# A change to a kernel

A Trainium2 kernel in raw Bass. Each change is traced through the code before it is run; then its result is given, and at the end why.

## The inputs

From the reference program:

~~~python
D_MODEL = 1024
BATCH = 1
SEQ = 1024
DEPTH = 1
N_FOX_HEADS = 8
FOX_HEAD_DIM = 64
FOX_WIDTH = N_FOX_HEADS * FOX_HEAD_DIM
N_DIFF_HEADS = 4
DIFF_QK_DIM = 64
DIFF_V_DIM = 2 * DIFF_QK_DIM
DIFF_QK_WIDTH = N_DIFF_HEADS * 2 * DIFF_QK_DIM
DIFF_WIDTH = N_DIFF_HEADS * DIFF_V_DIM
MIX_WIDTH = FOX_WIDTH + DIFF_WIDTH
IN_SIZES = (FOX_WIDTH, FOX_WIDTH, FOX_WIDTH, N_FOX_HEADS,
            DIFF_QK_WIDTH, DIFF_QK_WIDTH, DIFF_WIDTH)
IN_WIDTH = sum(IN_SIZES)
IN_SPLITS = tuple(int(v) for v in np.cumsum(IN_SIZES)[:-1])
ROPE_THETA = 500000.0
ROPE_DIM = DIFF_QK_DIM // 4
D_FF = 2816
FFN_RESIDUAL_WEIGHT = 0.5
Q_BLOCK = 128
RMS_EPS = 1e-6
DEPTH_2 = 2
CHUNK = 64
N_META = 16
EPS = 1e-6
N_EVEN = (DEPTH_2 + 1) // 2
N_ODD = DEPTH_2 // 2
CONV_W = 4
LRU_WIDTH = D_MODEL
LRU_BLOCKS = 4
LRU_BLOCK = LRU_WIDTH // LRU_BLOCKS
RG_LRU_C = 8.0
SSD_WIDTH = D_MODEL
SSD_HEAD_DIM = 64
SSD_HEADS = SSD_WIDTH // SSD_HEAD_DIM
SSD_GROUPS = 2
SSD_HPG = SSD_HEADS // SSD_GROUPS
def setup_inputs(seed=0):
    out = dict(first_inputs(seed))
    for name, value in second_inputs(seed + 1).items():
        if name != "x":
            out[name + "_2"] = value
    return out
def setup_inputs(seed=0):
    import zlib
    import numpy as np
    out = dict(_drawn_inputs(seed))
    spreads = {}
    factors = {'ffn1_post_g': 3.858,
     'mix_post_g': 3.456,
     'fox_forget_b': 8.0,
     'diff_lambda_q1': 8.0,
     'diff_subln_g': 4.391,
     'ffn2_pre_g': 5.502,
     'ffn2_post_g': 7.944,
     'lru_b_a_2': 8.0,
     'lru_b_x_2': 5.633,
     'ssd_d_2': 4.597,
     'ssd_norm_2': 2.852,
     'odd_norm_2': 3.24}
    for name, (base, spread) in spreads.items():
        noise = np.random.default_rng([zlib.crc32(name.encode()), seed]).standard_normal(out[name].shape)
        drawn = base * np.exp(spread * noise) if base else spread * noise
        out[name] = __import__('jax').numpy.asarray(drawn.astype(out[name].dtype))
    for name, factor in factors.items():
        out[name] = (out[name] * factor).astype(out[name].dtype)
    return out
~~~

## The kernel

This version passes the check below. Parts that the changes do not touch are left out, as marked.

~~~python
import math
import concourse.bass as bass
from concourse import mybir
import numpy as np
STOP = "all"
MARKS = []
D = 1024
T1 = 1024
META = 16
T2 = T1 + META
FF = 2816
EPS = 1e-6
NEG = -1e30
FFN_CHUNKS = [(0, 512), (512, 1024)]
# ... lines 15 to 28 left out
UNIT_AT = {name: n for n, name in enumerate(UNITS)}
VEC = {}
# ... lines 31 to 42 left out
class Prog:
# ... lines 44 to 47 left out
        self.waited = {}
        self.dman = {}
    def wait(self, eng, toks):
        for t in toks:
            if t is None:
                continue
            if isinstance(t, list):
                self.wait(eng, t)
                continue
            sem, v = t
            if self.waited.get((eng, sem), 0) < v:
                self.waited[(eng, sem)] = v
                self.q[eng].append(("wait", sem, v))
    def do(self, eng, fn, *toks):
        self.wait(eng, toks)
# ... lines 63 to 65 left out
    def act(self, fn, *toks):
        return self.do("act", fn, *toks)
    def dve(self, fn, *toks):
        return self.do("dve", fn, *toks)
    def pool(self, fn, *toks):
        return self.do("pool", fn, *toks)
    def act_raw(self, fn):
        self.q["act"].append(("ins", fn, None, 0))
    def pe(self, fns, *toks):
        self.wait("pe", toks)
        for fn in fns[:-1]:
            self.q["pe"].append(("ins", fn, None, 0))
        self.n["pe"] += 1
        self.q["pe"].append(("ins", fns[-1], "pe", 1))
        return ("pe", self.n["pe"])
    def dma(self, eng, sem, fn, *toks):
        self.wait(eng, toks)
        self.dman[sem] = self.dman.get(sem, 0) + 16
        self.q[eng].append(("ins", fn, sem, 16))
        return (sem, self.dman[sem])
class Weights:
    NRAW, NSPL = 2, 3
    def __init__(self, P, order, dram, raw, hi, lo, COPY, SUB):
        self.P, self.order, self.dram = P, order, dram
# ... lines 90 to 93 left out
        self.loaded, self.parted, self.free = {}, {}, {}
    def _load(self, i):
        s = i % self.NRAW
        src = self.dram[UNIT_AT[self.order[i]]]
        dst = self.raw[s][:, :]
# ... lines 99 to 109 left out
    def get(self, name):
        i = len(self.asked)
        self.asked.append(name)
        if self.order is None:
            return i, self.hi[0], self.lo[0], []
        assert self.order[i] == name
        while self.nsplit <= min(i + 1, len(self.order) - 1):
            while self.nload <= min(self.nsplit + 1, len(self.order) - 1):
                if self.nload >= self.NRAW and (self.nload - self.NRAW) not in self.parted:
                    break
                self._load(self.nload)
                self.nload += 1
            self._split(self.nsplit)
            self.nsplit += 1
        while self.nload < len(self.order) and (self.nload - self.NRAW) in self.parted:
            self._load(self.nload)
            self.nload += 1
        return i, self.hi[i % self.NSPL], self.lo[i % self.NSPL], self.parted[i]
    def done(self, i, tok):
        self.free[i] = tok
def emit(nc, A, S, order):
    ALU = mybir.AluOpType
    ACT = mybir.ActivationFunctionType
    AX = mybir.AxisListType
    P = Prog()
    W = Weights(P, order, A["w"], S["raw"], S["whi"], S["wlo"], ACT.Copy, ALU.subtract)
    PS = S["ps"]
    bankfree = {b: [] for b in range(8)}
    RES, XH, XL = S["res"], S["xh"], S["xl"]
    TT = S["t"]
    vec, mat = S["vec"], S["mat"]
    def mark(name):
        if order is not None:
            MARKS.append((name, sum(1 for q in P.q["pe"] if q[0] == "ins")))
# ... lines 144 to 146 left out
    def m(name):
        if name in MATS2:
            i = MATS2.index(name)
            return S["mat2"][:, i * 128:(i + 1) * 128]
        i = MATS.index(name)
        return mat[:, i * 128:(i + 1) * 128]
    def bank(b, n=512, p0=0, p1=128):
        return PS[p0:p1, b * 512:b * 512 + n]
    def load(eng, sem, dst, src, *toks):
        return P.dma(eng, sem, lambda e: e.dma_start(dst, src), *toks)
# ... lines 157 to 160 left out
    tb = [P.dve(lambda e: e.tensor_copy(idb[:, :], m("ident")), tc),
          P.dve(lambda e: e.tensor_copy(cmb[:, :], TT[0][:, 0:128]), tc),
          P.dve(lambda e: e.tensor_copy(smb[:, :], TT[0][:, 128:256]), tc)][-1]
    def mm3(out, whi, wlo, xhi, xlo, first, last):
        return [lambda e: e.matmul(out, whi, xhi, start=first, stop=False),
                lambda e: e.matmul(out, wlo, xhi, start=False, stop=False),
                lambda e: e.matmul(out, whi, xlo, start=False, stop=last)]
    def group(b, n, parts, *toks):
        assert b not in statbusy
        P.wait("pe", [bankfree[b]])
        by = [t for t in toks if isinstance(t, KToks)]
        P.wait("pe", [t for t in toks if not isinstance(t, KToks)])
        for k, (wh, wl, xh, xl) in enumerate(parts):
            t = P.pe(mm3(bank(b, n), wh, wl, xh, xl, k == 0, k == len(parts) - 1),
                     *[q[k] for q in by])
        bankfree[b] = [t]
        tick(len(parts) // 2 + 1)
        return t
    def unit8(wh, wl, c0, c1, XHt=None, XLt=None, K=8):
        XHt, XLt = XHt or XH, XLt or XL
        return [(wh[:, k * 128:(k + 1) * 128], wl[:, k * 128:(k + 1) * 128],
                 XHt[:, k, c0:c1], XLt[:, k, c0:c1]) for k in range(K)]
    def act_(out, in_, func, **kw):
        return lambda e: e.activation(out, in_, func, **kw)
    def tt_(out, a, b, op):
        return lambda e: e.tensor_tensor(out, a, b, op)
    def ts_(out, a, s1, s2, op0, op1=ALU.bypass):
        return lambda e: e.tensor_scalar(out, a, s1, s2, op0, op1)
    def stt_(out, a, s1, b, op0, op1):
        return lambda e: e.scalar_tensor_tensor(out, a, s1, b, op0, op1)
    def cp_(out, a):
        return lambda e: e.tensor_copy(out, a)
    def mm_(out, lhsT, rhs, start=True, stop=True, skip=False):
        return lambda e: e.matmul(out, lhsT, rhs, start=start, stop=stop, skip_group_check=skip)
    def tr_(out, in_, n=128):
        return lambda e: e.transpose(out, in_, m("ident")[0:n, 0:n])
# ... lines 197 to 200 left out
    def stats(src, KT, c0, c1, srctoks, p, dim, factor, busy):
        n = c1 - c0
        bk, rs = 2 + p, 2 + 2 * p
        R, V = TT[rs][:, 0:n], TT[5][:, 0:n]
        busy.add(bk)
        for k in range(KT):
# ... lines 207 to 209 left out
            a = P.act(act_(SQ, src(k, c0, c1), ACT.Square), tfree[s], srctoks[k])
            g = P.pe([mm_(bank(bk, n), m("ones"), SQ, k == 0, k == KT - 1, True)],
                     a, bankfree[bk] if k == 0 else None, tc)
            tfree[s] = [g]
            yield
        d = P.dve(ts_(V, bank(bk, n), 1.0 / dim, EPS, ALU.mult, ALU.add), g, tfree[5])
        bankfree[bk] = [d]
        busy.discard(bk)
        a = P.act(act_(R, V, ACT.Ln), d, tfree[rs])
        a = P.act(act_(R, R, ACT.Exp, scale=-0.5), a)
        d = P.dve(tt_(V, R, V, ALU.mult), a)
        d = P.dve(stt_(V, V, -0.5 * factor, R, ALU.mult, ALU.mult), d)
        d = P.dve(stt_(R, V, 1.5 * factor, R, ALU.add, ALU.mult), d)
        tfree[5] = [d]
        tfree[rs] = [d]
        yield d
    sq_ = [0]
    tm_ = [0]
    statbusy = set()
    def tmp_slot(n):
        s = (3, 7)[tm_[0] % 2]
        tm_[0] += 1
        return s, TT[s][:, 0:n]
    def chain(p, dst, srctoks, post, pre, KT=8, dim=D, k0=0):
        rs = 2 + 2 * p
        if post is not None:
            acc, gname, factor, c0, c1 = post
            n = c1 - c0
            R = TT[rs][:, 0:n]
            for tr in stats(acc, KT, c0, c1, srctoks, p, D, factor, statbusy):
                yield
            ready = []
            for k in range(KT):
                s, tmp = tmp_slot(n)
# ... lines 244 to 250 stand in the diff
            srctoks = ready
        src, gname, c0, c1 = pre
        n = c1 - c0
        R = TT[rs][:, 0:n]
        for tr in stats(src, KT, c0, c1, srctoks, p, dim, 1.0, statbusy):
            yield
        for k in range(KT):
            s, tmp = tmp_slot(n)
            d = P.dve(stt_(tmp, src(k, c0, c1), v(gname, k0 + k), R, ALU.mult, ALU.mult), tr, tfree[s], tc)
            tfree[rs] = [d]
            xh, xl = XH[:, k0 + k, c0:c1], XL[:, k0 + k, c0:c1]
            a = P.act(act_(xh, tmp, ACT.Copy), d, xfree_[0])
            q = (P.dve if k % 2 else P.pool)(tt_(xl, tmp, xh, ALU.subtract), a, xfree_[0])
            tfree[s] = [q]
# ... lines 265 to 270 stand in the diff
    class Chains:
        def __init__(self, gens, outs, per=1):
            self.gens, self.outs, self.per = gens, outs, per
            self.steps = [0] * len(gens)
            self.over = [False] * len(gens)
            self.open = len(gens)
        def step(self, i):
            if i >= self.open or (i >= 2 and not self.over[i - 2]) or self.over[i]:
                return False
            try:
                next(self.gens[i])
                self.steps[i] += 1
            except StopIteration:
                self.over[i] = True
            return True
        def advance(self):
            for i in range(len(self.gens)):
                if not self.over[i]:
                    done = self.step(i)
                    if i + 1 < len(self.gens) and self.steps[i] > LAG:
                        self.step(i + 1)
                    return done
            return False
        def __getitem__(self, c):
            last = self.per * (c + 1) - 1
            while not self.over[last]:
                assert self.advance()
            out = KToks()
            for i in range(self.per * c, last + 1):
                out += self.outs[i]
            return out
        def all(self):
            return [self[c] for c in range(len(self.gens) // self.per)]
    background = []
    def tick(n=1):
        for _ in range(n):
            while background and all(background[0].over):
# ... lines 308 to 310 left out
    def chains(specs, xfree, per=1, **kw):
        xfree_[0] = xfree
        outs = [[] for _ in specs]
        gens = [chain(i % 2, outs[i], s[0], s[1], s[2], **dict(kw, **(s[3] if len(s) > 3 else {})))
                for i, s in enumerate(specs)]
        c = Chains(gens, outs, per)
        background.append(c)
        return c
    res_src = lambda k, a, b: RES[:, k, META + a:META + b]
    h_src = lambda k, a, b: RES[:, k, a:b]
    def ffn(f, xt, nxt):
        ACC, H_H, H_L = S["acc"], S["hh"], S["hl"]
        T = FFN_CHUNKS
        mark(f"ffn{f}")
# ... lines 325 to 328 left out
        def gate_up(j):
            ig, gh, gl, gt = W.get(f"G{f}.{j}")
            iu, uh, ul, ut = W.get(f"U{f}.{j}")
            s = j % 4
            for c, (c0, c1) in enumerate(T):
# ... lines 334 to 340 left out
                d1 = P.act(lambda e, ea=ea, g_=g_: e.activation(ea, g_, ACT.Silu), tg, tfree[ta])
                d2 = P.dve(lambda e, ea=ea, eb=eb, u_=u_: e.tensor_tensor(eb, u_, ea, ALU.mult),
# ... lines 343 to 348 left out
            W.done(ig, tg)
            W.done(iu, tu)
        def down_group(b, c, ft, un):
            iw, wh, wl, wt = un
            c0, c1 = T[c]
            pb = 4 + nb[0] % 4
            nb[0] += 1
            parts = []
            for k in range(2):
                o = k * 512 + ft % 4 * 128
                s = (2 * b + k) % 4
                parts.append((wh[:, o:o + 128], wl[:, o:o + 128], H_H[:, s, c0:c1], H_L[:, s, c0:c1]))
            t = group(pb, 512, parts, wt, hready[2 * b, c], hready[2 * b + 1, c])
            acc, pp = ACC[:, ft, c0:c1], bank(pb)
            d = P.dve(cp_(acc, pp) if b == 0 else tt_(acc, acc, pp, ALU.add), t)
            bankfree[pb] = [d]
            acctok[c][ft] = [d]
            return t
        def down(b):
            for h in range(2):
                un = W.get(f"D{f}.{b}.{h}")
# ... lines 370 to 372 left out
                W.done(un[0], t)
# ... lines 374 to 381 left out
        un = [W.get(f"D{f}.10.{h}") for h in range(2)]
        for ft in range(8):
            down_group(10, 0, ft, un[ft // 4])
        exp_ln_tables()
        mark("post")
        out = nxt(lambda k, a, b: ACC[:, k, a:b], f"ffn{f}_post_g", 0.5, acctok, [xdone])
        out.open = 1
        for ft in range(8):
            t = down_group(10, 1, ft, un[ft // 4])
            if ft == 3:
                W.done(un[0][0], t)
        W.done(un[1][0], t)
        out.open = len(out.gens)
        return out
    def to_first(gpre):
        def make(acc, gpost, factor, acctok, xfree):
            return chains([(acctok[c], (acc, gpost, factor, c0, c1), (res_src, gpre, c0, c1))
                           for c, (c0, c1) in enumerate(FFN_CHUNKS)], xfree)
        return make
    def to_second(acc, gpost, factor, acctok, xfree):
        return chains([(acctok[min(c, 1)], (acc, gpost, factor, max(c0 - META, 0), c1 - META),
                        (h_src, "even_norm_2", c0, c1)) for c, (c0, c1) in enumerate(CHUNKS)], xfree)
    def softplus(out, tmp, src, srctok, tmpfree, outfree):
        d = P.dve(ts_(tmp, src, 40.0, None, ALU.min), srctok, tmpfree)
        a = P.act(act_(tmp, tmp, ACT.Exp), d)
        a = P.act(act_(tmp, tmp, ACT.Ln, bias=1.0), a)
# ... lines 408 to 416 stand in the diff
        SUBG = LAM[:, 256:384]
        sm = lambda i, n=1: SM[:, i:i + n]
        d = []
        for i in range(2):
            q, k = LAM[:, 128 * i:128 * i + 64], LAM[:, 128 * i + 64:128 * i + 128]
            d1 = P.dve(lambda e, q=q, k=k, i=i: e.scalar_tensor_tensor(
                q, q, 1.0, k, ALU.mult, ALU.mult, accum_out=sm(i)), tlam)
            d.append(P.act(act_(sm(i), sm(i), ACT.Exp), d1))
        d1 = P.dve(tt_(sm(0), sm(0), sm(1), ALU.subtract), d)
        tnl = P.dve(ts_(sm(0), sm(0), 0.2, -1.0, ALU.add, ALU.mult), d1)
        tsg = P.dve(ts_(SUBG, SUBG, 0.8, None, ALU.mult), tlam)
        NLAM = sm(0)
        mark("mix")
        i24, wh, wl, wt = W.get("IN.24")
        tg = []
        for c, (c0, c1) in enumerate(T):
            tg.append(group(c, 512, unit8(wh, wl, c0, c1), wt, xt[c]))
        W.done(i24, tg[1])
        z8 = PT[0][0:8, 0:1024]
        e8 = PT[1][0:8, 0:1024]
        fb = v("fox_forget_b")[0:8, :]
        for c, (c0, c1) in enumerate(T):
            d = P.dve(ts_(z8[:, c0:c1], bank(c, 512, 0, 8), fb, -1.0, ALU.add, ALU.mult), tg[c], tc,
                      tfree[6], tfree[7])
            bankfree[c] = [d]
        d = softplus(z8, e8, z8, d, tfree[4] + tfree[5], None)
        dz = P.dve(lambda e: e.memset(e8, 0.0), d)
        dn = P.dve(lambda e: e.tensor_tensor_scan(NC8[0:8, :], z8, e8, 0.0, ALU.add, ALU.add), dz, d)
        CT = sm(64, 64)
        tct = P.pe([mm_(PS[:, 8 * b:8 * b + 8], NC8[0:8, 128 * b:128 * b + 128], m("ident")[0:8, 0:8])
                    for b in range(8)], dn, bankfree[0])
        dct = P.dve(cp_(CT, PS[:, 0:64]), tct)
# ... lines 449 to 510 stand in the diff
                bankfree[b0] = bankfree[b0 + 1] = [a]
            dr = P.dve(lambda e: e.reciprocal(ri, rs), a)
            return a, dr
        def stage_b(n, t, qb, i, ta):
            nk = 128 * (qb + 1)
            pb = n % 2
            fns = [tr_(PS[:, 2048 + 128 * k:2176 + 128 * k], PP[pb][:, 128 * k:128 * k + 128])
                   for k in range(qb + 1)]
            tp = P.pe(fns, ta, bankfree[4], bankfree[5], tc)
            pfree[pb] = [tp]
            s = n % 2
            dst, src = PT[s][:, 0:nk], PS[:, 2048:2048 + nk]
            te = P.act(act_(dst, src, ACT.Copy), tp, ptfree[s]) if n % 2 else \
                P.dve(cp_(dst, src), tp, ptfree[s])
            bankfree[4] = bankfree[5] = [te]
            return te
        def stage_c(n, t, qb, i, te, dr):
            s = n % 2
# ... lines 529 to 558 stand in the diff
                d = P.dve(tt_(z, y, y, ALU.mult), a)
# ... lines 560 to 576 stand in the diff
            for p in ready:
# ... lines 578 to 631 stand in the diff
        tfree[4] = tfree[5] = list(ptfree[1])
        if STOP == "ot":
# ... lines 634 to 640 stand in the diff
                x, xh, xl = OT[:, k, c0:c1], XH[:, k, c0:c1], XL[:, k, c0:c1]
                a = P.act(act_(xh, x, ACT.Copy), state["ot"], xdone)
                p = P.dve(tt_(xl, x, xh, ALU.subtract), a)
                toks.append([a, p])
        osplit = toks[-1]
        acctok = [[None] * 8, [None] * 8]
        S_acc = S["acc"]
        out = nxt(lambda k, a, b: S_acc[:, k, a:b], "mix_post_g", 1.0, acctok, None)
        out.open = 0
        mark("out")
        for f in range(8):
            iw, wh, wl, wt = W.get(f"OUT.{f}")
            for c, (c0, c1) in enumerate(T):
                b = (2 * f + c) % 8
                t = group(b, 512, unit8(wh, wl, c0, c1), wt, osplit)
                d = P.dve(cp_(S_acc[:, f, c0:c1], bank(b)), t, osplit)
                bankfree[b] = [d]
                acctok[c][f] = [d]
                if f == 7:
                    xfree_[0] = [t]
                    out.open = c + 1
            W.done(iw, t)
        mark("post")
        return out
    def evac3(unit, fn, xt, b0, *toks):
        iw, wh, wl, wt = W.get(unit)
        for c, (c0, c1) in enumerate(CHUNKS):
            b = b0 + c
            t = group(b, c1 - c0, unit8(wh, wl, c0, c1), wt, xt[c], *toks)
            bankfree[b] = [fn(c, c0, c1, bank(b, c1 - c0), t)]
        W.done(iw, t)
    def conv4(out, x, wname, nw, bname, tile, srctoks, free):
        d = P.dve(ts_(out, x[:, 0:T2], v(wname, tile), v(bname, tile), ALU.mult, ALU.add), srctoks, free)
        for k in range(1, 4):
            d = P.dve(stt_(out, x[:, k:k + T2], v(wname, nw * k + tile), out, ALU.mult, ALU.add), d)
        return d
    def even(xt):
        V = S["lru"]
# ... lines 679 to 681 left out
        sm = V["sm"]
        AC, N8 = sm[:, 32:40], sm[:, 40:48]
        def decay():
            L, E1, Z, Z2, AC, N8 = [sm[:, 8 * i:8 * i + 8] for i in range(6)]
            lam = vec[:, VEC["lru_lambda_2"]:VEC["lru_lambda_2"] + 8]
            d = P.dve(ts_(L, lam, -1.0, None, ALU.mult), tc, lru_t)
            d = P.dve(tt_(E1, L, lam, ALU.min), d)
            a = P.act(act_(E1, E1, ACT.Exp), d)
            d = P.dve(ts_(Z, E1, 2.0, None, ALU.add), a)
# ... lines 691 to 693 left out
            d = P.dve(ts_(AC, Z2, 1.0 / 17, 1.0 / 15, ALU.mult, ALU.add), d)
            for q in (13, 11, 9, 7, 5, 3, 1):
                d = P.dve(tt_(AC, AC, Z2, ALU.mult), d)
                d = P.dve(ts_(AC, AC, 1.0 / q, None, ALU.add), d)
            d = P.dve(tt_(AC, AC, Z, ALU.mult), d)
            d = P.dve(ts_(L, L, 0.0, 8.0, ALU.max, ALU.mult), d)
# ... lines 700 to 705 left out
        R_, I_, A_, L_ = TB
# ... lines 707 to 711 left out
        for g in range(4):
# ... lines 713 to 735 left out
            for tj in range(2):
                tile = 2 * g + tj
                st = {0: [], 1: [], 2: []}
                for which, dst, bname in ((0, R_, "lru_b_a_2"), (1, I_, "lru_b_x_2")):
                    for c, (c0, c1) in enumerate(CHUNKS):
                        b = 3 * which + c
                        parts = []
# ... lines 743 to 762 left out
                at = P.act(act_(L_, R_, ACT.Tanh, scale=s8), st[0], ts8, tbfree[3])
# ... lines 764 to 782 left out
            for hh in range(2):
                iw, wh, wl, wt = W.get(f"EO.{g}.{hh}")
                for fi in range(4):
                    f = 4 * hh + fi
                    for c, (c0, c1) in enumerate(CHUNKS):
                        b = 6 + ynb[0] % 2
                        ynb[0] += 1
                        parts = [(wh[:, k * 512 + fi * 128:k * 512 + fi * 128 + 128],
# ... lines 791 to 803 left out
        tsp = P.dma("pool", "spill", lambda e: e.dma_start(A["rs"], RES[:, :, :]), d)
        V = S["ssd"]
        X, BC, BT, DT = V["x"], V["bc"], V["bt"], V["dt"]
        XIN, CV = V["xin"], V["cv"]
# ... lines 808 to 822 left out
        for k in range(12):
# ... lines 824 to 831 left out
            dst = CV if k < 8 else BC[:, k - 8, :]
            a = P.act(act_(dst, CV, ACT.Silu), d, lru_end)
            cvfree = [a]
            if k < 10:
                src = dst
# ... lines 837 to 852 left out
        toks = []
# ... lines 854 to 862 left out
        dd = [P.dve(cp_(DT[:, 0:8, :], PS[:, 1536:1664].rearrange("p (a b) -> p a b", a=8)), t, lru_end),
              P.dve(cp_(DT[0:16, 8, :], PS[0:16, 1664:1680]), t)]
        bankfree[3] = [dd[1]]
        dtt = dd[1]
        mark("scan")
        Q = S["scan"]
# ... lines 869 to 876 left out
        fr = {}
# ... lines 878 to 988 left out
        for c0, c1 in CHUNKS:
# ... lines 990 to 994 left out
        back = {}
# ... lines 996 to 1006 left out
        toks = [[None] * 8 for _ in CHUNKS]
        late = {}
# ... lines 1009 to 1032 left out
    def odd(xt):
        V = S["odd"]
        OT, Q_, K_, VT, VR = V["ot"], V["q"], V["k"], V["vt"], V["vr"]
        SPB, EB_, WB, AB = V["sp"], V["e"], V["w"], V["acc"]
# ... lines 1037 to 1053 left out
        state = {"z": gst[0] + gst[1], "v": gst[0]}
        free = {}
        pend = []
        last = {}
        def stage_a(it):
# ... lines 1059 to 1065 left out
            fns = [mm_(out, K_[64 * i:64 * i + 64, s0:s0 + ks], Q_[64 * i:64 * i + 64, a0:c1],
# ... lines 1067 to 1071 left out
            tp = P.pe(fns, bankfree[b], state["q"], state["k"], tb)
# ... lines 1073 to 1101 left out
        def stage_b(it, d, cur):
# ... lines 1103 to 1109 left out
            fns = [mm_(out, m("ntri")[0:ks, 0:ks], SPB[s][0:ks, 0:x1 - x0], False, top, True)]
# ... lines 1111 to 1114 left out
            tp = P.pe(fns, d, tacc)
# ... lines 1116 to 1122 left out
        def stage_c(it, a):
# ... lines 1124 to 1129 left out
            tp = P.pe([mm_(out, VT[0:ks, kb, 64 * i:64 * i + 64], WB[n % 2][0:ks, 0:x1 - x0],
# ... lines 1131 to 1140 left out
        def step(it):
            if it is not None:
                d, tacc = stage_a(it)
                pend.append([it, d, tacc, None])
            k = len(pend) - (1 if it is not None else 0)
            ready = pend[:k]
            late = [p for p in ready if p[3] is not None]
            for p in ready:
                if p[3] is None:
                    p[3] = stage_b(p[0], p[1], p[2])
                    break
            for p in late[:1]:
                stage_c(p[0], p[3])
                pend.remove(p)
        osplit = KToks([None] * 8)
        gtok = {}
        def gate(k, tvr):
            tl = P.dma("pool", "gin", lambda e: e.dma_start(VR, A["gs"][k]), gst[0], gst[1], tvr, state["v"])
# ... lines 1159 to 1165 left out
        for t in range(8):
# ... lines 1167 to 1178 left out
            tq = proj(f"Q.{t}", Q_, 0.125, 0, qd)
            tk = proj(f"Q.{8 + t}", K_, 1.0, 3, qd)
            tv = proj(f"Q.{16 + t}", VR, 1.0, 0, state["v"])
            for part in range(3):
                bs = blk[4 * part:4 * part + 4]
                b = 3 + part
                tp = P.pe([tr_(PS[0:w, b * 512 + 128 * j:b * 512 + 128 * j + 128], VR[:, t0:t0 + w])
# ... lines 1186 to 1211 left out
    def final(toks):
        exp_ln_tables()
        for ci, (c0, c1) in enumerate(CHUNKS):
            c0 = max(c0, META)
            n = c1 - c0
            rs = 2 + 2 * (ci % 2)
            for tr in stats(h_src, 8, c0, c1, toks[ci], ci % 2, D, 1.0, statbusy):
                pass
            for k in range(8):
                s, tmp = (3, 7, 0, 1)[k % 4], TT[(3, 7, 0, 1)[k % 4]][:, 0:n]
# ... lines 1222 to 1226 left out
    def finish(src_toks):
# ... lines 1228 to 1230 left out
        P.wait("pool", [t])
    def run():
        tx = [[], []]
        for c, (c0, c1) in enumerate(FFN_CHUNKS):
# ... lines 1235 to 1240 left out
        xt = chains([(tx[c], None, (res_src, "ffn1_pre_g", c0, c1)) for c, (c0, c1) in enumerate(FFN_CHUNKS)], [])
        xt = ffn(1, xt, to_first("mix_pre_g"))
        if STOP == "ffn1":
            return finish(xt.all())
        xt = mixer(xt, to_first("ffn2_pre_g"))
        if xt is None:
            return
        if STOP == "mix":
            return finish(xt.all())
        P.wait("act", [tm])
        P.wait("dve", [tm])
        xt = ffn(2, xt, to_second)
        if STOP == "ffn2":
            return finish(xt.all())
        xt = even(xt)
        if STOP in ("lru", "even"):
            return finish(xt.all() if STOP == "even" else xt)
        toks = odd(xt)
# ... lines 1259 to 1262 left out
    P.wait("sp", [(sem, v) for sem, v in sorted(P.dman.items())])
    return P, W
def layout(nc, ctx):
    F32, F32R, BF = mybir.dt.float32, mybir.dt.float32r, mybir.dt.bfloat16
    base = 16512
    S = {}
    def at(name, shape, dt, off):
        return nc.alloc_sbuf_tensor_at(name, [128] + shape, dt, offset=off)
    o = base
    S["vec"] = at("vec", [NVEC], F32, o)
    o += (NVEC * 4 + 31) // 32 * 32
    S["mat"] = at("mat", [len(MATS) * 128], F32, o)
    o += len(MATS) * 512
    S["mat2"] = at("mat2", [len(MATS2) * 128], F32, o)
    lam = at("mlam", [384], F32, o)
    otm = at("motm", [128], F32, o + 1536)
    o += len(MATS2) * 512
    for n in ("idb", "cmb", "smb"):
        S[n] = at(n, [128], BF, o)
        o += 256
    S["raw"] = [at(f"raw{i}", [1024], F32, o + 4096 * i) for i in range(2)]
    o += 8192
    S["whi"] = [at(f"whi{i}", [1024], F32R, o + 8192 * i) for i in range(3)]
    S["wlo"] = [at(f"wlo{i}", [1024], F32R, o + 8192 * i + 4096) for i in range(3)]
    o += 24576
    S["res"] = at("res", [8, T2], F32, o)
    o += 8 * T2 * 4
    S["xh"] = at("xh", [8, T2], F32R, o)
    S["xl"] = at("xl", [8, T2], F32R, o + 8 * T2 * 4)
    o += 2 * 8 * T2 * 4
    free0 = o
    print("free region", 229344 - free0)
    arena = at("arena", [(229344 - free0) // 4], F32, free0)
    def cut(off, shape):
        n = 1
        for k in shape:
            n *= k
        ap = arena[:, off // 4:off // 4 + n]
        return ap if len(shape) == 1 else ap.rearrange("p (a b) -> p a b", a=shape[0])
    S["acc"] = cut(0, [8, T1])
    S["hh"] = at("hh", [4, T1], F32R, free0 + 32768)
    S["hl"] = at("hl", [4, T1], F32R, free0 + 49152)
    S["t"] = [cut(off + 2048 * i, [512]) for off in (65536, 57344) for i in range(4)]
# ... lines 1306 to 1320 stand in the diff
    S["yh"], S["yl"] = at("yh", [2, T2], F32R, f + 16640), at("yl", [2, T2], F32R, f + 24960)
    V = S["lru"] = {}
    V["xin"] = cut(33280, [T2 + 8])
    V["u"] = [cut(37472 + 4160 * i, [T2]) for i in range(2)]
    V["tb"] = [cut(45792 + 4160 * i, [T2]) for i in range(4)]
    V["sm"] = cut(62432, [64])
    V = S["ssd"] = {}
    V["x"] = cut(0, [9, 1024])
    V["bc"] = cut(36864, [4, T2])
    V["bt"] = cut(53504, [9, 256])
    V["dt"] = cut(62720, [9, 16])
    V["xin"] = cut(63296, [T2 + 8])
    V["cv"] = cut(67488, [T2])
    V["zin"] = [cut(4160 * i, [T2]) for i in range(2)]
    ar2 = at("arena2", [2 * 8 * T2], F32, free0 - 2 * 8 * T2 * 4)
    Q = S["scan"] = {}
    pos = 0
    for name, num, width in (("state", 2, 512), ("gt", 2, 1024), ("m", 2, 1024), ("cbm", 2, 128),
                             ("xd", 2, 512), ("xs", 2, 512), ("tx", 2, 512), ("y", 2, 1024),
                             ("ad", 2, 16), ("ex", 2, 48), ("ddt", 2, 16)):
        Q[name] = []
        for _ in range(num):
            Q[name].append(ar2[:, pos:pos + width])
            pos += width
    Q["aneg"] = ar2[:, pos:pos + 16]
    V = S["odd"] = {}
    V["ot"] = cut(0, [8, T2])
    V["q"], V["k"], V["vr"] = (cut(33280 + 4160 * i, [T2]) for i in range(3))
    V["vt"] = cut(45760, [9, 128])
    pos = 50368
    for name, num in (("sp", 3), ("e", 2), ("w", 2), ("acc", 3)):
        V[name] = [cut(pos + 1408 * i, [352]) for i in range(num)]
        pos += 1408 * num
    S["ps"] = ctx.enter_context(nc.psum_tensor("ps", [128, 4096], F32))
    return S
def build(nc, A):
    from contextlib import ExitStack
    with ExitStack() as ctx:
        S = layout(nc, ctx)
        _, W = emit(nc, A, S, None)
        P, _ = emit(nc, A, S, W.asked)
# ... lines 1362 to 1364 left out
        def play(eng, key):
            for item in P.q[key]:
                if item[0] == "wait":
                    eng.wait_ge(sems[item[1]], item[2])
                else:
                    ins = item[1](eng)
                    if item[2] is not None:
                        ins.then_inc(sems[item[2]], item[3])
        @block.tensor
        def _(eng):
            play(eng, "pe")
        @block.scalar
        def _(eng):
            play(eng, "act")
        @block.vector
        def _(eng):
            play(eng, "dve")
        @block.gpsimd
        def _(eng):
            play(eng, "pool")
        @block.sync
        def _(eng):
            play(eng, "sp")
def _tiles(w):
    K, N = w.shape
# ... lines 1390 to 1405 left out
    put("IN", _tiles(w))
# ... lines 1407 to 1436 left out
def _mats():
    p = np.arange(128)
    i, j = p[:, None], p[None, :]
    M = {"ident": i == j, "ones": i >= 0 * j, "triu": i <= j, "low": i > j}
    M = {k: a.astype(np.float32) for k, a in M.items()}
    M["ntri"] = -(i >= j).astype(np.float32)
    M["nones"] = -np.ones((128, 128), np.float32)
    rot = np.zeros((128, 128), np.float32)
# ... lines 1445 to 1459 left out
def kernel(**inputs):
    import concourse.bacc as _bacc
    from concourse.bass_utils import run_bass_kernel_spmd as _run
    I = {k: np.asarray(a) for k, a in inputs.items()}
    fm = lambda a: np.ascontiguousarray(a.T.reshape(8, 128, -1).transpose(1, 0, 2))
    lam = np.concatenate([I[f"diff_lambda_{n}"].reshape(-1) for n in ("q1", "k1", "q2", "k2")]
# ... lines 1466 to 1478 left out
    A = {}
    for name, a in arrays.items():
        A[name[3:-5]] = nc.dram_tensor(name, a.shape, mybir.dt.from_np(a.dtype), kind="ExternalInput").ap()
    A["out"] = nc.dram_tensor("out_0_dram", (128, 8, T1), mybir.dt.float32, kind="ExternalOutput").ap()
    A["zs"] = nc.dram_tensor("zs_scratch", (8, 128, T2), mybir.dt.float32).ap()
    A["gs"] = nc.dram_tensor("gs_scratch", (8, 128, T2), mybir.dt.float32).ap()
    A["rs"] = nc.dram_tensor("rs_scratch", (128, 8, T2), mybir.dt.float32).ap()
# ... lines 1486 to 1489 left out
~~~

## The check

Each version is built for the chip and then run in the instruction-level simulator with its race detector on. The run must end, and the outputs must be finite and agree with the reference within bounds. A version can fail by a data race, a semaphore race, a deadlock, NaN or inf, wrong values, a read of memory that it has not written, or a refusal by the build. The simulator fills memory that was never written with NaN and refuses most reads of bytes that still belong to an earlier tile. The race detector takes semaphore waits and drains, with what follows from them, as order. Queue order serves between TensorE's matmuls and transposes, except in the row-tile case below; on another engine it does not order a compute instruction's write after an earlier compute instruction's read, whatever the distance. It also counts as data races, when nothing orders them, two engines on one PSUM bank and 32-partition quadrant, reads included; two matmuls from different row tiles of one tiling mode into one bank and quadrant; and two Pool instructions in which different Q7 cores both read or both write the same 16 partitions, the cores being counted from each operand's start partition. A wait on an engine's compute instruction covers its earlier compute instructions. Most reads of SBUF or PSUM bytes last written under another tensor's name are refused, padding included.

## Change 1, to the kernel above

~~~diff
--- before.py
+++ after.py
@@ -244,7 +244,7 @@
                 d = P.dve(stt_(tmp, acc(k, c0, c1), v(gname, k), R, ALU.mult, ALU.mult), tr, tfree[s])
                 tfree[rs] = [d]
                 yk = RES[:, k, META + c0:META + c1]
-                d = (P.pool if k % 2 else P.dve)(tt_(yk, yk, tmp, ALU.add), d)
+                d = (P.pool if k % 2 else P.dve)(tt_(yk, yk, tmp, ALU.add), d, resback[0])
                 tfree[s] = [d]
                 ready.append([d])
                 yield
@@ -265,6 +265,13 @@
             dst.append([a, q, d])
             yield
     xfree_ = [[]]
+    resback = [None]
+    def spill(xt):
+        xt.all()
+        return P.dma("pool", "spill", lambda e: e.dma_start(A["rs"], RES[:, :, :]),
+                     [(q, P.n[q]) for q in ("dve", "pool", "act")])
+    def restore_tile(f, *toks):
+        return P.dma("pool", f"back{f}", lambda e: e.dma_start(RES[:, f, :], A["rs"][:, f, :]), *toks)
     LAG = 10
     class KToks(list):
         pass
@@ -408,9 +415,9 @@
         return P.dve(tt_(out, src, tmp, ALU.max), a, outfree)
     def mixer(xt, nxt):
         M = S["mix"]
-        OT, QT, KT_, VT = S["ot"], M["q"], M["k"], M["vt"]
-        NCB, NC8, COS, SIN = M["ncb"], M["nc8"], M["cos"], M["sin"]
-        PT, PP, OTM, SM, LAM = M["pt"], M["p"], M["otm"], M["sm"], M["lam"]
+        OT, OTM = S["ot"], M["otm"]
+        NC8, COS, SIN = M["nc8"], M["cos"], M["sin"]
+        PT, PP, SM, LAM = M["pt"], M["p"], M["sm"], M["lam"]
         T = FFN_CHUNKS
         exp_ln_tables()
         tlam = load("sp", "lam", LAM[:, :], A["lam"])
@@ -449,62 +456,101 @@
         bankfree[0] = [dct]
         ptfree = [[dn], [dn]]
         pfree = [tfree[0] + tfree[1], tfree[2] + tfree[3]]
-        qfree, kfree, vfree, ncfree, otmfree = [], [], [], [dn], []
-        rope_free = []
-        trope = None
+        otmfree = [None, None]
         smfree = {}
         pend = []
-        def project(unit, dst, scale, free, b0):
-            iw, wh, wl, wt = W.get(unit)
-            out = []
-            for c, (c0, c1) in enumerate(T):
-                t = group(b0 + c, 512, unit8(wh, wl, c0, c1), wt, xt[c])
-                a = P.act(act_(dst[:, c0:c1], bank(b0 + c), ACT.Copy, scale=scale), t, free)
-                bankfree[b0 + c] = [a]
-                out.append(a)
-            W.done(iw, t)
-            return out
-        def rope(X, toks):
-            for c, (c0, c1) in enumerate(T):
-                t = P.pe([mm_(bank(2 + c), m("rot"), X[:, c0:c1])], toks[c], bankfree[2 + c])
-                tmp = PT[1][:, c0:c1]
-                d1 = P.dve(tt_(tmp, bank(2 + c), SIN[:, c0:c1], ALU.mult), t, ptfree[1], trope)
-                bankfree[2 + c] = [d1]
-                d2 = P.dve(tt_(X[:, c0:c1], X[:, c0:c1], COS[:, c0:c1], ALU.mult), toks[c], t)
-                toks[c] = P.dve(tt_(X[:, c0:c1], X[:, c0:c1], tmp, ALU.add), d1, d2)
-            ptfree[1] = [toks[1]]
-            return toks
-        state = {}
+        late_tr = []
+        tiles = {}
+        last = {}
+        tsp = spill(xt)
+        def project(t):
+            s = t % 2
+            QT, KT_, VT, NCB = M["q"][s], M["k"][s], M["vt"][s], M["ncb"][s]
+            VR, RT = M["vr"], M["rt"]
+            o, u = (0 if t < 4 else 12), t % 4
+            free = [last.get(("s", t - 2)), last.get(("v", t - 2)), tsp]
+            tl = {}
+            if t == 4:
+                last["rope"] = load("pool", "rope", M["cs"][:, :, :], A["rope"], ("dve", P.n["dve"]),
+                                    last.get(("s", 2)))
+            trope = last.get("rope")
+            for which, dst, scale in (("q", QT, 0.125), ("k", KT_, 1.0), ("v", VR, 1.0)):
+                iw, wh, wl, wt = W.get(f"IN.{o + 4 * 'qkv'.index(which) + u}")
+                fr = last.get("vr") if which == "v" else free
+                toks = []
+                for c, (c0, c1) in enumerate(T):
+                    P.wait("pe", [bankfree[7], wt, xt[c]])
+                    parts = unit8(wh, wl, c0, c1)
+                    for k, (a, b, x, y) in enumerate(parts):
+                        tk = P.pe(mm3(bank(7), a, b, x, y, k == 0, k == 7))
+                        if k < 7:
+                            yield
+                    a = P.act(act_(dst[:, c0:c1], bank(7), ACT.Copy, scale=scale), tk, fr, tsp)
+                    bankfree[7] = [a]
+                    toks.append(a)
+                    yield
+                W.done(iw, tk)
+                if t >= 4 and which != "v":
+                    for c, (c0, c1) in enumerate(T):
+                        X, tmp = dst[:, c0:c1], RT[:, c0:c1]
+                        tr = P.pe([mm_(bank(7), m("rot"), X)], toks[c], bankfree[7])
+                        d1 = P.dve(tt_(tmp, bank(7), SIN[:, c0:c1], ALU.mult), tr, trope, tsp)
+                        bankfree[7] = [d1]
+                        d2 = P.pool(tt_(X, X, COS[:, c0:c1], ALU.mult), toks[c], tr, trope)
+                        toks[c] = P.dve(tt_(X, X, tmp, ALU.add), d1, d2)
+                        yield
+                tl[which] = toks
+            for h in range(2):
+                tp = P.pe([tr_(PS[:, 3584 + 128 * k:3712 + 128 * k], VR[:, 512 * h + 128 * k:512 * h + 128 * k + 128])
+                           for k in range(4)], tl["v"], bankfree[7], tc)
+                a = P.act(act_(VT[:, 4 * h:4 * h + 4, :], bank(7).rearrange("p (a b) -> p a b", a=4),
+                               ACT.Copy), tp, free)
+                bankfree[7] = [a]
+                yield
+            last["vr"] = tp
+            tl["v"] = a
+            if t < 4:
+                tl["nc"] = []
+                for i in range(2):
+                    h = 2 * t + i
+                    sel = m("ident")[0:8, h:h + 1].to_broadcast([8, 128])
+                    for c, (c0, c1) in enumerate(T):
+                        tp = P.pe([mm_(bank(7), sel, NC8[0:8, c0:c1])], bankfree[7], dn)
+                        dd = P.dve(cp_(NCB[i][:, c0:c1], bank(7)), tp, tsp)
+                        bankfree[7] = [dd]
+                        tl["nc"].append(dd)
+                        yield
+            tiles[t] = tl
         def stage_a(n, t, qb, i):
             nk = 128 * (qb + 1)
             pb = n % 2
             b0 = 2 * pb
+            QT, KT_, NCB, state = M["q"][t % 2], M["k"][t % 2], M["ncb"][t % 2], tiles[t]
             fns = []
             for c0 in range(0, nk, 512):
                 c1 = min(nk, c0 + 512)
                 o = PS[:, b0 * 512 + c0:b0 * 512 + c1]
-                last = c1 == nk
                 fns.append(mm_(o, QT[64 * i:64 * i + 64, 128 * qb:128 * qb + 128],
-                               KT_[64 * i:64 * i + 64, c0:c1], True, not last))
+                               KT_[64 * i:64 * i + 64, c0:c1], True, c1 != nk))
             fns.append(mm_(PS[:, b0 * 512 + nk - 128:b0 * 512 + nk], idb[:, :], cmb[:, :], False, True))
             ts = P.pe(fns, state["q"], state["k"], bankfree[b0], bankfree[b0 + 1], tb)
-            state["sdone"] = ts
+            last["s", t] = ts
             pp = PP[pb][:, 0:nk]
             src = PS[:, b0 * 512:b0 * 512 + nk]
-            j = 4 * (n % 3)
+            j = 4 * (n % 4)
             mx, bias, rs, ri = sm(8 + j), sm(9 + j), sm(10 + j), sm(11 + j)
             if t < 4:
                 nc_ = NCB[i][:, 0:nk]
                 d = P.dve(lambda e, sc=src: e.tensor_tensor_reduce(
                     out=pp, in0=sc, in1=nc_, scale=1.0, scalar=-3e38, op0=ALU.add, op1=ALU.max,
-                    accum_out=mx), ts, pfree[pb], state["nc"], smfree.get(n % 3))
+                    accum_out=mx), ts, pfree[pb], state["nc"], smfree.get(n % 4))
                 bankfree[b0] = bankfree[b0 + 1] = [d]
                 src = pp
                 c = CT[:, 8 * qb + 2 * t + i:8 * qb + 2 * t + i + 1]
                 d = P.dve(tt_(mx, mx, c, ALU.subtract), d, dct)
                 db = P.dve(stt_(bias, mx, -1.0, c, ALU.mult, ALU.subtract), d)
             else:
-                d = P.dve(lambda e: e.tensor_reduce(mx, src, AX.X, ALU.max), ts, smfree.get(n % 3))
+                d = P.dve(lambda e: e.tensor_reduce(mx, src, AX.X, ALU.max), ts, smfree.get(n % 4))
                 db = P.dve(ts_(bias, mx, -1.0, None, ALU.mult), d)
             a = P.act(act_(pp, src, ACT.Exp, bias=bias, accum_out=rs), db, pfree[pb])
             if t >= 4:
@@ -529,30 +575,31 @@
             w = 64 if t < 4 else 128
             o = i * 64 if t < 4 else 0
             out = PS[:, 3072:3072 + w]
+            VT, OT2 = M["vt"][t % 2], OTM[n // 2 % 2]
             fns = [mm_(out, PT[s][:, 128 * k:128 * k + 128], VT[:, k, o:o + w], k == 0, k == qb)
                    for k in range(qb + 1)]
-            tp = P.pe(fns, te, bankfree[6], state["v"])
+            tp = P.pe(fns, te, bankfree[6], tiles[t]["v"])
             ptfree[s] = [tp]
-            state["vdone"] = tp
-            j = 4 * (n % 3)
+            last["v", t] = tp
+            j = 4 * (n % 4)
             rs, ri = sm(10 + j), sm(11 + j)
+            of = otmfree[n // 2 % 2]
             if t < 4:
-                d = P.dve(ts_(OTM[:, o:o + w], out, ri, None, ALU.mult), tp, dr, otmfree)
+                d = P.dve(ts_(OT2[:, o:o + w], out, ri, None, ALU.mult), tp, dr, of)
             elif i == 0:
-                d = P.dve(ts_(OTM[:, :], out, ri, None, ALU.mult), tp, dr, otmfree)
-                state["o1"] = d
+                d = P.dve(ts_(OT2[:, :], out, ri, None, ALU.mult), tp, dr, of)
+                last["o1"] = d
             else:
                 d = P.dve(tt_(ri, ri, NLAM, ALU.mult), dr, tnl)
-                d = P.dve(stt_(OTM[:, :], out, ri, OTM[:, :], ALU.mult, ALU.add), tp, d, state["o1"])
+                d = P.dve(stt_(OT2[:, :], out, ri, OT2[:, :], ALU.mult, ALU.add), tp, d, last["o1"])
             bankfree[6] = [d]
-            smfree[n % 3] = [d]
+            smfree[n % 4] = [d]
             if i == 0:
                 return
             if t >= 4:
-                x, y, z, sq = sm(20), sm(21), sm(22), PS[:, 3712:3840]
-                d = P.dve(lambda e: e.scalar_tensor_tensor(sq, OTM[:, :], 1.0, OTM[:, :], ALU.mult,
-                                                           ALU.mult, accum_out=x), d, bankfree[7])
-                bankfree[7] = [d]
+                x, y, z, sq = sm(28), sm(29), sm(30), M["sq"]
+                d = P.dve(lambda e: e.scalar_tensor_tensor(sq, OT2[:, :], 1.0, OT2[:, :], ALU.mult,
+                                                           ALU.mult, accum_out=x), d)
                 d = P.dve(ts_(x, x, 1.0 / 128, EPS, ALU.mult, ALU.add), d)
                 a = P.act(act_(y, x, ACT.Ln), d)
                 a = P.act(act_(y, y, ACT.Exp, scale=-0.5), a)
@@ -560,17 +607,29 @@
                 d = P.dve(tt_(z, z, x, ALU.mult), d)
                 d = P.dve(ts_(z, z, -0.5, 1.5, ALU.mult, ALU.add), d)
                 d = P.dve(tt_(y, y, z, ALU.mult), d)
-                d = P.dve(stt_(OTM[:, :], OTM[:, :], y, SUBG, ALU.mult, ALU.mult), d, tsg)
-            tp = P.pe([tr_(PS[:, 3584:3712], OTM[:, :])], d, bankfree[7], tc)
-            otmfree[:] = [tp]
-            a = P.act(act_(OT[:, t, 128 * qb:128 * qb + 128], PS[:, 3584:3712], ACT.Copy), tp)
-            bankfree[7] = [a]
-            state["ot"] = a
-        def step(item):
+                d = P.dve(stt_(OT2[:, :], OT2[:, :], y, SUBG, ALU.mult, ALU.mult), d, tsg)
+            late_tr.append((n, t, qb, d))
+        def stage_d(n, t, qb, d):
+            OT2 = OTM[n // 2 % 2]
+            tp = P.pe([tr_(PS[:, 3328:3456], OT2[:, :])], d, bankfree[6], tc)
+            otmfree[n // 2 % 2] = tp
+            a = P.act(act_(OT[:, t, 128 * qb:128 * qb + 128], PS[:, 3328:3456], ACT.Copy), tp)
+            bankfree[6] = bankfree[6] + [a]
+            last["ot"] = a
+        fill = [None]
+        def work(n):
+            for _ in range(n):
+                if fill[0] is not None and next(fill[0], "end") == "end":
+                    fill[0] = None
+        def step(item, w=0):
+            late = late_tr[:]
+            del late_tr[:]
             if item is not None:
-                n = item[0]
                 ta, dr = stage_a(*item)
                 pend.append([item, ta, dr, None])
+            for x in late:
+                stage_d(*x)
+            work(w // 2)
             k = len(pend) - (1 if item is not None else 0)
             ready = pend[:k]
             late = [p for p in ready if p[3] is not None]
@@ -578,54 +637,28 @@
                 if p[3] is None:
                     p[3] = stage_b(*p[0], p[1])
                     break
+            work(w - w // 2)
             for p in late[:1]:
                 stage_c(*p[0], p[3], p[2])
                 pend.remove(p)
+        mark("mixp0")
+        for _ in project(0):
+            pass
         n = 0
         for t in range(8):
-            o = 0 if t < 4 else 12
-            u = t % 4
-            if t == 4:
-                trope = P.dma("pool", "rope", lambda e: e.dma_start(M["cs"][:, :, :], A["rope"]), ncfree)
-            mark(f"mixp{t}")
-            sd = state.get("sdone")
-            tq = project(f"IN.{o + u}", QT, 0.125, sd, 0)
-            tk = project(f"IN.{o + 4 + u}", KT_, 1.0, sd, 2)
-            while pend:
-                step(None)
-            if t >= 4:
-                tq = rope(QT, tq)
-                tk = rope(KT_, tk)
-            vr = PT[0]
-            tv = project(f"IN.{o + 8 + u}", vr, 1.0, ptfree[0], 0)
-            tp = P.pe([tr_(PS[:, 2048 + 128 * k:2176 + 128 * k], vr[:, 128 * k:128 * k + 128])
-                       for k in range(8)], tv, bankfree[4], bankfree[5], tc)
-            ptfree[0] = [tp]
-            a = P.act(act_(VT[:, :, :], PS[:, 2048:3072].rearrange("p (a b) -> p a b", a=8), ACT.Copy),
-                      tp, state.get("vdone"))
-            bankfree[4] = bankfree[5] = [a]
-            state["q"], state["k"], state["v"] = tq, tk, a
-            if t < 4:
-                toks = []
+            mark("att")
+            fill[0] = project(t + 1) if t < 7 else None
+            for qb in range(8):
                 for i in range(2):
-                    h = 2 * t + i
-                    sel = m("ident")[0:8, h:h + 1].to_broadcast([8, 128])
-                    for c, (c0, c1) in enumerate(T):
-                        b = 6 + c
-                        tp = P.pe([mm_(bank(b), sel, NC8[0:8, c0:c1])], bankfree[b], dn)
-                        dd = P.dve(cp_(NCB[i][:, c0:c1], bank(b)), tp, state.get("sexp"))
-                        bankfree[b] = [dd]
-                        toks.append(dd)
-                state["nc"] = toks
-            mark("att")
-            for qb in (0, 7, 1, 6, 2, 5, 3, 4):
-                for i in range(2):
-                    step((n, t, qb, i))
+                    step((n, t, qb, i), 4)
                     n += 1
-            ncfree = [("dve", P.n["dve"]), ("pe", P.n["pe"])]
+            work(1000)
         xdone = [("pe", P.n["pe"])]
-        while pend:
+        while pend or late_tr:
             step(None)
+        aend = [(q, P.n[q]) for q in ("pe", "dve", "act", "pool")]
+        resback[0] = [restore_tile(f, aend) for f in range(8)]
+        state = {"ot": last["ot"]}
         tfree[0] = tfree[1] = list(pfree[0])
         tfree[2] = tfree[3] = list(pfree[1])
         tfree[6] = tfree[7] = list(ptfree[0])
@@ -634,7 +667,6 @@
             t = P.dma("pool", "out", lambda e: e.dma_start(A["out"], OT), state["ot"])
             P.wait("pool", [t])
             return None, None
-        mark("osplit")
         toks = []
         for k in range(8):
             for c, (c0, c1) in enumerate(T):
@@ -1306,15 +1338,25 @@
     S["ot"] = cut(0, [8, T1])
     M = S["mix"] = {}
     q0 = 32768
-    M["q"], M["k"] = cut(q0, [T1]), cut(q0 + 4096, [T1])
-    M["vt"] = cut(q0 + 8192, [8, 128])
-    M["ncb"] = [cut(q0 + 12288 + 4096 * i, [T1]) for i in range(2)]
+    ar3 = at("arena3", [8 * T2], F32, free0 - 3 * 8 * T2 * 4)
+    def cut3(off, shape):
+        n = 1
+        for k in shape:
+            n *= k
+        ap = ar3[:, off // 4:off // 4 + n]
+        return ap if len(shape) == 1 else ap.rearrange("p (a b) -> p a b", a=shape[0])
+    M["q"], M["k"] = [cut(q0, [T1]), cut3(0, [T1])], [cut(q0 + 4096, [T1]), cut3(4096, [T1])]
+    M["vt"] = [cut(q0 + 8192, [8, 128]), cut3(8192, [8, 128])]
+    M["ncb"] = [[cut(q0 + 12288 + 4096 * i, [T1]) for i in range(2)],
+                [cut3(16384 + 4096 * i, [T1]) for i in range(2)]]
+    M["vr"], M["rt"] = cut3(12288, [T1]), cut3(24576, [T1])
+    M["sq"] = cut3(29184, [128])
     M["nc8"] = cut(q0 + 20480, [T1])
     cs = M["cs"] = cut(q0 + 12288, [2, T1])
     M["cos"], M["sin"] = cs[:, 0, :], cs[:, 1, :]
     M["pt"] = [cut(q0 + 24576 + 4096 * i, [T1]) for i in range(2)]
     M["p"] = [cut(q0 + 32768 + 4096 * i, [T1]) for i in range(2)]
-    M["otm"], M["lam"] = otm, lam
+    M["otm"], M["lam"] = [otm, cut3(28672, [128])], lam
     M["sm"] = cut(q0 + 40960, [128])
     f = free0
     S["uh"], S["ul"] = at("uh", [2, T2], F32R, f), at("ul", [2, T2], F32R, f + 8320)
~~~

### Trace

1. The diff in order.
 - `chain`: the residual add `yk` also waits on `resback[0]`.
 - `spill` and `restore_tile`: new DMAs RES to `A["rs"]` and back, on semaphores "spill" and "back0".."back7".
 - `mixer` head: NCB, QT, KT_, VT become two-slot.
 - `project`: now a generator. It uses bank 7 only, VR, RT, and a `rope` load at t == 4.
 - `stage_a`: slots by t % 2, statistics by n % 4.
 - `stage_c`: two OTM slots, sq in SBUF, the transpose deferred to `late_tr`.
 - `stage_d`: transpose into PS 3328:3456 (bank 6). `work` and `step` interleave it.
 - Main loop: qb runs 0..7. Then a drain, and RES is restored in 8 tiles.
 - `layout`: `arena3` at free0 - 3*8*T2*4, holding slot 1, VR, RT, sq and OTM[1].

2. Placement. res, xh and xl are each 8*1040*4 = 33280 bytes, ending at free0. So `arena3` starts exactly at res and has its size. The cuts are q 0, k 4096, vt 8192, vr 12288, ncb 16384 to 24576, rt 24576 to 28672, otm to 29184, sq to 29696. All are below 33280 and disjoint.

3. Are writes to `arena3` held behind the spill? The q, k and v copies wait on `tsp` on ACT, and the VT copy has it in `free`. On DVE, project(0) waits `tsp` at its NCB copies, before any stage_c, so OTM[1] (first at n = 2) and sq come later. RT waits it by name. Closed.

4. NCB slot reuse. project(t+1) writes the slot that t-1 read, on DVE, waiting on `tp`. The tensor_tensor_reduce reads of t-1 precede ACT's Exp, which stage_b waits for on PE. `tp` is a later PE instruction, so the write is ordered.

5. VT reuse. At step n = 16t, `free` takes `last["v", t-1]`, while stage_c of 16t-2 and 16t-1 is pending. Is the token stale? Four yields a step, and three units of 16 yields, put VT's transposes about twelve steps later. Those PE instructions follow the pending stage_c matmuls, and ACT waits on `tp`, which covers them. For q and k, all stage_a calls of t-1 were already emitted. Closed.

6. cs over NCB slot 0. project(4) starts in t = 3, after the last slot 0 read at t = 2. The load waits `("dve", P.n["dve"])`, which covers those reads. t = 3 uses slot 1. COS is read on Pool and SIN on DVE, both with `trope`. Pool touches SBUF only, which is legal, with all operands starting on partition 0.

7. RT is single. For k, chunk 0, the DVE write waits `tr`. PE had waited bankfree[7], and since d1 of q chunk 1 came after the add of q chunk 0, that read is covered. The next tile is covered the same way through d1 of k chunk 1. X is read by PE, then Pool's d2 waits `tr`, then the DVE add waits d2.

8. Banks. stage_a uses 0 to 3, stage_b 4 and 5, stage_c and stage_d 6, project 7. In bank 6, stage_d's transpose waits stage_c's DVE read, then `bankfree[6] + [a]` makes the next stage_c wait for ACT. The old sq at PS 3712 in bank 7 is gone, so a half-finished projection in bank 7 is not disturbed. The transpose clears bits in bank 6 only after its group has ended, as the Trainium skill's PSUM page describes zero regions.

9. OTM and statistics. Pair p has stage_c(2p+1) at step 2p+3 and stage_d at 2p+4. The slot is rewritten at step 2p+6, waiting `otmfree`. For statistics, j = 0, 4, 8, 12 gives columns 8 to 23, and 28 to 30 hold x, y, z, clear of CT at 64. stage_c(n-4) runs at step n-2, before stage_a(n). The drain `while pend or late_tr` empties both lists.

10. Weights and deadlock. Each `W.get` in `project` follows the previous `W.done`, and every token names something already emitted, so there is no cycle. All generators end at `work(1000)`, and `tiles[t]` exists before use.

11. The spill's source. It is `RES[:, :, :]`, columns 0 to 1039, including META columns 0 to 15. Its waits are `[(q, P.n[q]) for q in ("dve", "pool", "act")]`. Who writes each column? Columns 16 to 1039 come from the x loads and the ffn1 adds on DVE and Pool, whose order is covered by those counts. Columns 0 to 15 are outside `META + c0:META + c1` and are touched by no engine in ffn1. The first printed reader is `h_src` with c0 = 0 in `to_second`, and directly before that ffn the code has `P.wait("act", [tm])` and `P.wait("dve", [tm])`. That makes `tm` the load of the META columns. Its own line is among the lines left out in `run`.

12. Is `tm` waited for before the spill? The two waits come after `mixer` returns, while `spill(xt)` is inside `mixer`. A wait on DVE, Pool or ACT counts brings in only what those engines had waited for, and no printed earlier line waits `tm`. Queue position alone does not put the spill's read after `tm`'s write, even if `tm` was issued first. The Trainium skill's DMA page says that two DMAs are not ordered by queue or engine, and that a DMA reading what an earlier one wrote must wait for its completion semaphore. So the spill reads 8 x 16 columns that the META load writes, with nothing between. The `arena3` and restore writes over the same bytes inherit the missing order.

13. Could a shared semaphore close it? A wait on an x load's value would cover `tm` if `tm` came earlier on that semaphore. The separate ACT and DVE waits suggest otherwise, though the left-out lines decide.

14. Restore. `aend` covers PE, DVE, ACT and Pool after the drain, and DVE had waited `tsp`, so `A["rs"]` is complete when read. The chain waits all eight tokens on both DVE and Pool. RES is then written under its own name before it is read.

15. Weighing. Slot, bank and arena reuse all close. What remains is the full-width spill against the META load, unordered on every schedule as far as the printed lines show, and reached before attention starts. In time the load has very likely landed, so values would be right, but a race detector that counts only waits should report it. The forecast is a data race, with the unseen `tm` line as the main doubt.

Verdict before the run: it fails with a data race (chance of passing: 24 in 100).

### Result

The version failed with a data race.

~~~text
RaceCondition: Single-core race (core 0)
READ(res_65) without proper synchronization with prior op WRITE(res_65) that updates s_meta to 16, but this READ only waited on s_meta >= 0. Both are SDMA packets (numbered per (queue, engine) ring, over the whole run, in the order their producers registered them): prior is packets on HWDGE queue of Activation (qActDynamicHW) engines 0,1,2,3,4,5,6,7,8,9,10,11,12,13,14,15 (#7 on engine 0); current is packets on SWDGE queue 0 (qPoolDynamic) engines 0,1,2,3,4,5,6,7,8,9,10,11,12,13,14,15 (#4 on engine 0): different DMA queues, and nothing but a waited semaphore orders packets across queues. Remedy [cut]
Prior Instruction I-21428 : ACT DMACopy out=[dt.float32@res_65_set:[[8320, 128], [1040, 8], [1, 16]]] in=[dt.float32@in_meta_dram_set:[[16, 1024], [1, 1], [1, 16]]] queue=qActDynamicHW mode=Copy oob_is_err=True cce_op=AluOpType.bypass single_packet=False ant_dge_precooked=False  update:S[s_meta]+=16
Current Instruction I-33844 :  PL DMACopy wait:S[s_act]>=252 out=[dt.float32@rs_scratch_set:[[8320, 128], [1, 8320]]] in=[dt.float32@res_65_set:[[8320, 128], [1, 8320]]] queue=qPoolDynamic mode=Copy oob_is_err=True cce_op=AluOpType.bypass single_packet=False ant_dge_precooked=False  update:S[s_spill]+=16
~~~

## Trying a fix

Step 12 found this. The prior write is the ACT load of `in_meta` into `res_65`, which raises `s_meta` to 16; the current read is the Pool `spill`, which waited only `s_meta` >= 0. Pool must wait `tm` before `mixer` issues that spill. The remedy text is cut.

~~~diff
--- before.py
+++ after.py
@@ -1275,4 +1275,5 @@
         if STOP == "ffn1":
             return finish(xt.all())
+        P.wait("pool", [tm])
         xt = mixer(xt, to_first("ffn2_pre_g"))
         if xt is None:
~~~

Pool now waits for the META load before it issues the spill. Every first write to `arena3` follows `tsp`, and the restore follows on Pool, so both inherit that order. The token was emitted earlier, since `run` uses it right after `mixer` with no left-out line between, so no cycle arises. The remaining risk is a second fault behind the first, in the reused slots or in left-out users of the `back` semaphores; the recount finds none. Chance of passing: 84 in 100.

The patched version passed the check.

The pass confirms that the wait on `tm` orders the spill, and with it the `arena3` writes and the restore, behind the META load; the patched version was not run on a chip. It cures the fault. The wait stands before `mixer`, so any Pool instruction that `mixer` emits ahead of the spill also waits for the load: that overlap is given up.

## Why change 1 failed

The Trainium skill's page on DMA gives the rule: a shared queue or engine does not order a DMA's read after an earlier DMA's write, so a DMA that reads what an earlier one wrote must wait for its completion semaphore. In the kernel before the change, `P.wait("act", [tm])` and `P.wait("dve", [tm])` after `mixer` came before the printed META readers, and no printed line of `mixer` read those columns.

On a chip nothing would order the pair either. A late load would let stale META columns be saved and later restored. Whether it would ever be that late is not run.

The trace in hindsight. Steps 11 and 12 decided it, and they hold. Steps 11 to 13 rested on left-out lines: that `tm` is the META load, and on which semaphore. The message shows the load on a semaphore of its own, and the pass after a wait on `tm` bears out the reading of that token. Step 15's "very likely landed" is a guess about time, not run. The slot, bank and restore closures of steps 3 to 10 and 14 agree with the pass of the patched version, which keeps those lines. The trace named no second fault, and none showed.

To carry over. When a change adds a DMA that copies a whole buffer, list the writer of every column, including those loaded once and waited for only later. Check that the new DMA waits for each loading DMA's completion, directly or through an engine that already has.
